# A change to a kernel

A Trainium2 kernel in Tile. Each change is traced through the code before it is run; then its result is given, and at the end why.

## The inputs

From the reference program:

~~~python
D_MODEL = 2048
BATCH = 1
SEQ = 256
DEPTH = 1
D_MIX = D_MODEL
D_FOURIER = D_MIX // 2
N_FOURIER_GROUPS = 4
FOURIER_GROUP = D_FOURIER // N_FOURIER_GROUPS
D_MLSTM = D_MIX - D_FOURIER
N_MLSTM_HEADS = 4
HEAD_V = D_MLSTM // N_MLSTM_HEADS
HEAD_QK = HEAD_V // 2
D_QK = N_MLSTM_HEADS * HEAD_QK
N_GATES = 4 * N_MLSTM_HEADS
D_IN = D_FOURIER + 2 * D_QK + 2 * D_MLSTM + N_GATES
CHUNK = 64
D_FF = 5632
CONV_W = 3
N_MOD = 6
EPS = 1e-6
M_INIT = -1e30
SSM_WIDTH = 1024
SSM_GROUP = 16
SSM_GROUPS = SSM_WIDTH // SSM_GROUP
SSM_STATE = 64
DT_MIN = 1e-3
DT_MAX = 1e-1
N_HEADS = 16
N_KV = 4
HEADS_PER_KV = N_HEADS // N_KV
HEAD_DIM = 64
CMP_LEN = 32
CMP_STRIDE = 16
CMP_HID = 256
SEL_BLOCK = 64
N_SEL = 16
WINDOW = 512
Q_BLOCK = 128
SEL_FORCE = 1e4
NEG_INF = -1e30
N_BUCKETS = 32
MAX_DIST = 1024
Q_COLS = N_HEADS * HEAD_DIM
KV_COLS = N_KV * HEAD_DIM
NSA_GATE_COLS = 3 * N_HEADS
IN_COLS = SSM_WIDTH + Q_COLS + 6 * KV_COLS + NSA_GATE_COLS + 2 * D_MODEL
def setup_inputs(seed=0):
    out = dict(first_inputs(seed))
    for name, value in second_inputs(seed + 1).items():
        if name != "x":
            out[name + "_2"] = value
    return out
def setup_inputs(seed=0):
    import zlib
    import numpy as np
    out = dict(_drawn_inputs(seed))
    spreads = {}
    factors = {'norm1_w': 6.776,
     'mlstm_norm_w': 8.0,
     'norm2_w': 7.417,
     'b_conv': 7.484,
     'ssm_a_re_2': 200.0,
     'cmp_pos_2': 6.415,
     'ffn2_post_g_2': 3.473,
     'ssm_a_im_2': 31.44,
     'ssm_log_dt_2': 33.72,
     'ssm_b_re_2': 43.624,
     'ssm_b_im_2': 43.52,
     'ssm_c_re_2': 43.784,
     'ssm_c_im_2': 43.64}
    for name, (base, spread) in spreads.items():
        noise = np.random.default_rng([zlib.crc32(name.encode()), seed]).standard_normal(out[name].shape)
        drawn = base * np.exp(spread * noise) if base else spread * noise
        out[name] = jnp.asarray(drawn.astype(out[name].dtype))
    for name, factor in factors.items():
        out[name] = (out[name] * factor).astype(out[name].dtype)
    return out
~~~

## The kernel

This version passes the check below. Parts that the changes do not touch are left out, as marked.

~~~python
import math
import numpy as np
import concourse.bass as bass
from concourse import mybir
F32 = mybir.dt.float32
F32R = mybir.dt.float32r
ACT = mybir.ActivationFunctionType
ALU = mybir.AluOpType
PSUM = bass.MemoryType.PSUM
DRAM = bass.MemoryType.DRAM
P = 128
T = 256
D = 2048
KD = D // P
DFF = 5632
KF = DFF // P
EPS = 1e-6
NEG = -1e30
CH = 1024
NW = 15
def _cols(start, count):
    return np.arange(start, start + count)
HEAD_ORDER = [g * 4 + j for j in range(4) for g in range(4)]
PAIRS = [((2 * (m // 4)) * 4 + m % 4, (2 * (m // 4) + 1) * 4 + m % 4) for m in range(8)]
O_U = 0
O_Q = 1024
O_K = 1536
O_V = 2048
O_O = 3072
O_G = 4096
# ... lines 31 to 36 left out
def _tiles(cols, per=4, width=P):
    tiles = [cols[i:i + width] for i in range(0, len(cols), width)]
    return [tiles[i:i + per] for i in range(0, len(tiles), per)]
def _pairs(n_tiles, second):
    out = []
    for i in range(0, n_tiles, 2):
        out.append([_cols(i * P, P), _cols((i + 1) * P, P),
                    second + _cols(i * P, P), second + _cols((i + 1) * P, P)])
    return out
def _singles(n_tiles, second):
    return [[_cols(i * P, P), second + _cols(i * P, P)] for i in range(n_tiles)]
Q_COLS = np.concatenate([np.concatenate([W2_Q + h * 64 + np.arange(64) for h in pr]) for pr in PAIRS])
GN_COLS = np.concatenate([[W2_GN + h * 3 + b for h in HEAD_ORDER] for b in range(3)])
STREAMS = {
# ... lines 51 to 73 left out
def _chunks(kt, widths):
    n = sum(widths)
    kc = max(1, CH // n) if n >= P else kt
    return [(k, min(kc, kt - k)) for k in range(0, kt, kc)]
def _pack(w, kt, groups):
    out = []
    for tiles in groups:
        wg = w[:, np.concatenate(tiles)]
        n = wg.shape[1]
        wg = wg.reshape(kt, P, n)
        for k, kc in _chunks(kt, [len(t) for t in tiles]):
            out.append(wg[k:k + kc].transpose(1, 0, 2).ravel())
    return np.concatenate(out)
def _fm(v):
    return np.ascontiguousarray(np.asarray(v).reshape(-1, P).T)
PARAMS = [("c", 16), ("b_ada", 96), ("norm1_w", 16), ("mlstm_norm_w", 8), ("norm2_w", 16),
# ... lines 90 to 93 left out
POFF = {}
# ... lines 95 to 98 left out
NPAR = _o
def _rel_bucket(dist):
    dist = np.maximum(dist, 0)
    d_f = np.maximum(dist, 1).astype(np.float32)
    large = 16 + (np.log(d_f / np.float32(16)) / np.float32(math.log(64)) * np.float32(16)).astype(np.int32)
    return np.where(dist < 16, dist, np.minimum(large, 31))
# ... lines 105 to 119 left out
    live = (np.arange(T) >= 31).astype(np.float32).reshape(2, P).T
# ... lines 121 to 128 left out
def prepare(inp):
# ... lines 130 to 158 left out
    out["params"] = np.ascontiguousarray(np.concatenate(cols, axis=1))
    bg = a["b_gates"]
    out["bg"] = np.ascontiguousarray(bg.reshape(16, 1))
    for n in ("b_re", "b_im"):
        b = sq(f"ssm_{n}_2").reshape(32, 2, 64, 16)
# ... lines 164 to 184 left out
class Builder:
    def __init__(self, tc, ap, out):
        self.tc = tc
        self.nc = tc.nc
        self.ap = ap
        self.out = out
        self.n = 0
        self.bg = []
        self.nraw = 0
        self.more = None
        self.nlo = 0
        self.more_lo = None
    def name(self, tag):
        self.n += 1
        return f"{tag}_{self.n}"
    def new(self, pool, tag, shape, dtype=F32, bufs=None):
        kw = {} if bufs is None else {"bufs": bufs}
        return pool.tile(list(shape), dtype, tag=tag, name=self.name(tag), **kw)
    def pair(self):
        return self.new(self.p_ring, "r", [P, 2, T], F32R)
    def halves(self, pool, tag, bufs=None):
        left = []
        def take():
            if not left:
                t = self.new(pool, tag, [P, 2, T], F32, bufs)
                left.extend([t[:, 1], t[:, 0]])
            return left.pop()
        return take
    def t1(self, dtype=F32):
        return self.new(self.p_tmp, "t1", [P, T], dtype, 6)
    def t2(self, dtype=F32):
        return self.new(self.p_tmp, "t2", [P, 2, T], dtype, 5)
    def ps(self):
        return self.new(self.p_ps, "ps", [P, 2, T], F32, 8)
    def par(self, name):
        o, w = POFF[name]
        return self.params[:, o:o + w]
    def act(self, out, in_, func, bias=None, scale=None, accum=None):
        kw = {}
        if bias is not None:
            kw["bias"] = bias
        if scale is not None:
            kw["scale"] = scale
        if accum is not None:
            kw["accum_out"] = accum
        return self.nc.scalar.activation(out=out, in_=in_, func=func, **kw)
    def tt(self, out, a, b, op):
        return self.nc.vector.tensor_tensor(out, a, b, op=op)
    def stt(self, out, a, s, b, op0, op1):
        return self.nc.vector.scalar_tensor_tensor(out=out, in0=a, scalar=s, in1=b, op0=op0, op1=op1)
    def ts(self, out, a, s1, s2, op0, op1=None, eng=None):
        kw = {} if op1 is None else {"op1": op1}
        return (eng or self.nc.vector).tensor_scalar(out=out, in0=a, scalar1=s1, scalar2=s2, op0=op0, **kw)
    def split(self, src, hi, lo):
        self.act(hi, src, ACT.Copy)
        self.tt(lo, src, hi.bitcast(F32), ALU.subtract)
    def fold(self, dst, bank):
        self.act(dst, bank[:, 1], ACT.Copy)
        self.tt(dst, bank[:, 0], dst, ALU.add)
        return dst
    def mm(self, out, lhsT, rhs, start, stop, skip=False):
        self.nc.tensor.matmul(out, lhsT, rhs, start=start, stop=stop, skip_group_check=skip)
    def raw(self):
        self.nraw += 1
        if self.more is not None and self.nraw % 3 == 0:
            return self.new(self.more, "wa", [P, CH], F32, 2)
        return self.new(self.p_w, "wr", [P, CH], F32, self.NB[0])
    def chunk(self, src, n):
        raw = self.raw()
        self.nc.sync.dma_start(raw[:, 0:n], src)
        hi = self.new(self.p_w, "wh", [P, CH], F32R, self.NB[1])
        self.nlo += 1
        if self.more_lo is not None and self.nlo % 3 == 0:
            lo = self.new(self.more_lo, "wx", [P, CH], F32R, 1)
        else:
            lo = self.new(self.p_w, "wl", [P, CH], F32R, self.NB[2])
        self.act(hi[:, 0:n], raw[:, 0:n], ACT.Copy)
        self.tt(lo[:, 0:n], raw[:, 0:n], hi[:, 0:n].bitcast(F32), ALU.subtract)
        return hi, lo
# ... lines 264 to 268 left out
        for gi, tiles in enumerate(groups):
# ... lines 270 to 322 left out
    def linear(self, *args, **kw):
        for _ in self.lin_steps(*args, **kw):
            self.background()
    def background(self):
        for item in self.bg:
            item[1] += item[2]
            while item[1] >= 1:
                item[1] -= 1
                next(item[0], None)
    def finish(self):
        for item in self.bg:
            for _ in item[0]:
                pass
        self.bg = []
    def new_stat(self):
        return {"n": 0}
    def add_square(self, st, src, scale=None):
        n = st["n"]
        st["n"] += 1
        if n == 0:
            st["acc"] = self.new(self.p_keep, "acc", [P, T], F32, 2)
            self.act(st["acc"], src, ACT.Square, scale=scale)
            return
        s = self.t1()
        self.act(s, src, ACT.Square, scale=scale)
        if n < 12:
            self.tt(st["acc"], st["acc"], s, ALU.add)
# ... lines 350 to 356 left out
    def add_mean(self, st, sq, first, last):
        self.mm(st["ps"][:, 0], self.ones_d, sq, first, last, True)
    def rsqrt(self, out, mean):
        s = self.t1()
        self.act(s, mean, ACT.Sqrt, bias=self.eps)
        self.nc.vector.reciprocal(out, s)
        return out
    def rstd(self, st):
        return self.rsqrt(self.new(self.p_keep, "rstd", [P, T], F32, 2), st["ps"][:, 0])
    def lazy(self, gen):
        box = []
        def body():
            box.append((yield from gen))
        g = body()
        self.bg.append([g, 0, 1])
        def get():
            for _ in g:
                pass
            return box[0]
        return get
    def warm_sqrt(self):
        s = self.new(self.p_keep, "warm", [P, 1])
        self.tc.keep_in_program_order(self.act(s, self.eps, ACT.Sqrt))
    def ada_part(self, part, dest):
        w = self.ap["w_ada"]
        ps = None
        for half in range(2):
            acc = self.new(self.p_ada, "acc", [P, CH], F32, 1)
            for k in range(KD):
                raw = self.raw()
                o = (((part - 2) * 2 + half) * KD + k) * P * CH
                self.nc.sync.dma_start(raw, w[o:o + P * CH].rearrange("(p n) -> p n", p=P))
                sc = self.silu_c[:, k:k + 1]
                if k == 0:
# ... lines 391 to 401 left out
    def strip_sum(self, bank, g, k, part, first, last):
        sc = self.silu_c[:, k:k + 1].to_broadcast([P, 32])
        self.mm(bank[32 * g:32 * g + 32], sc, part, first, last, True)
    def ada_strips(self, part, dest):
        w = self.ap["w_ada"]
        ps = None
        for half in range(2):
            bank = self.ps().rearrange("p a b -> p (a b)")
            for k in range(0, KD, 2):
                raws = []
                for kk in (k, k + 1):
                    raw = self.raw()
                    o = (((part - 2) * 2 + half) * KD + kk) * P * CH
                    self.nc.sync.dma_start(raw, w[o:o + P * CH].rearrange("(p n) -> p n", p=P))
                    raws.append(raw)
                for i in range(4):
# ... lines 418 to 420 left out
                yield
            acc = self.t2().rearrange("p a b -> p (a b)")
            self.act(acc, bank, ACT.Copy)
            if ps is None:
                ps = self.ps()
            for n in range(8):
                self.mm(ps[:, 0, half * 8 + n:half * 8 + n + 1], acc[:, n % 4 * P:(n % 4 + 1) * P],
                        self.strips[:, n // 4:n // 4 + 1], True, True)
        o, _ = POFF["b_ada"]
        self.tt(dest, ps[:, 0, 0:16], self.params[:, o + part * 16:o + part * 16 + 16], ALU.add)
        yield
    def modulated(self, xs, st, gain, shift):
        r = self.rstd(st)
        hs = []
        for k in range(KD):
            t = self.t1()
            self.stt(t, xs[k], gain[:, k:k + 1], r, ALU.mult, ALU.mult)
            x = self.pair()
            hi, lo = x[:, 0], x[:, 1]
            self.act(hi, t, ACT.Identity, bias=shift[:, k:k + 1])
            self.stt(lo, t, shift[:, k:k + 1], hi.bitcast(F32), ALU.add, ALU.subtract)
            hs.append(x)
        return hs
    def small(self, tag, shape, dtype=F32, bufs=1):
        return self.new(self.p_keep, tag, shape, dtype, bufs)
    def setup(self):
        nc = self.nc
        self.params = self.small("params", [P, NPAR])
        nc.sync.dma_start(self.params, self.ap["params"])
        self.eye = self.small("eye", [P, P])
        nc.sync.dma_start(self.eye, self.ap["eye"])
        self.ones_d = self.small("ones_d", [P, P])
        nc.gpsimd.memset(self.ones_d, 1.0 / D)
        self.ones = self.small("ones", [P, P])
        nc.gpsimd.memset(self.ones, 1.0)
        self.ones_col = self.ones[:, 0:1]
        self.strips = self.small("strips", [P, 3])
        nc.gpsimd.memset(self.strips, 0.0)
        for g in range(4):
            nc.gpsimd.memset(self.strips[32 * g:32 * g + 1, g % 2:g % 2 + 1], 1.0)
            nc.gpsimd.memset(self.strips[32 * g:32 * g + 1, 2:3], 1.0)
        self.eps = self.small("eps", [P, 1])
        nc.gpsimd.memset(self.eps, EPS)
        self.silu_c = self.small("silu_c", [P, KD])
        self.act(self.silu_c, self.par("c"), ACT.Silu)
        self.mod = self.small("mod", [P, 6, KD])
    def block1(self):
        nc, ap = self.nc, self.ap
        tc = self.tc
        xs = []
        with tc.tile_pool(name="mix1", bufs=1, reuse_waits="tile") as pm:
            self.more = pm
            h = []
            M = lambda dtype=F32: self.new(pm, "m", [P, T], dtype, 31)
            res = self.entry(pm, M, xs, h)
            def rest():
                yield from self.ada_strips(2, self.mod[:, 2])
                for part in (4, 3):
                    yield from self.ada_part(part, self.mod[:, part])
            self.ada = [rest(), 0, 1.6]
            self.bg = [self.ada]
            ys = self.mix1(pm, M, h, *res)
            del h
            st = self.new_stat()
            def ev(k, res):
                if k == 11:
                    self.warm_sqrt()
                self.stt(xs[k], res, self.mod[:, 2, k:k + 1], xs[k], ALU.mult, ALU.add)
                self.add_square(st, xs[k])
            self.ada[2] = 1.0
            self.linear("out1", lambda k: ys[k], tile_evac=ev)
            self.finish()
            self.more = None
            del ys
        gain = self.small("gain", [P, KD], bufs=2)
        self.stt(gain, self.mod[:, 4], 1.0, self.par("norm2_w"), ALU.add, ALU.mult)
        h = self.modulated(xs, st, gain, self.mod[:, 3])
        with tc.tile_pool(name="hid1", bufs=22, reuse_waits="tile") as ph:
            self.bg = [[self.ada_part(5, self.mod[:, 5]), 0, 0.25]]
            self.more_lo = ph
            hid = []
            wc = self.par("w_conv")
            bc = self.par("b_conv")
            def conv(dst, src, ch):
                self.act(dst, src, ACT.Identity, scale=wc[:, 88 + ch:89 + ch], bias=bc[:, ch:ch + 1])
                self.stt(dst[:, 1:T], src[:, 0:T - 1], wc[:, ch:ch + 1], dst[:, 1:T], ALU.mult, ALU.add)
                self.stt(dst[:, 0:T - 1], src[:, 1:T], wc[:, 176 + ch:177 + ch], dst[:, 0:T - 1], ALU.mult, ALU.add)
            def ev_up(gi, banks):
                if gi % 2 == 0:
                    self.av = self.t2(), self.t2()
                for n in range(2):
                    t = self.fold(self.t1(), banks[n])
                    conv(self.av[n][:, gi % 2], t, gi + n * KF)
                if gi % 2 == 1:
                    a, v = self.av
                    self.act(a, a, ACT.Silu)
                    hid.append(self.hidden(ph, a, v))
            self.linear("up1", lambda k: h[k], ev_up, wide=True)
            self.finish()
            del h
            self.st1, self.st2 = self.new_stat(), self.new_stat()
            nf = self.par("norm_f_w")
            ng = self.small("gain", [P, KD], bufs=2)
            self.tt(ng, nf, self.par("ffn1_pre_g_2"), ALU.mult)
            nxt = []
            def ev_down(k, res):
                if k == 11:
                    self.warm_sqrt()
                for part in (1, 0):
                    self.stt(xs[k], res[:, part], self.mod[:, 5, k:k + 1], xs[k], ALU.mult, ALU.add)
                x = self.pair()
                hi, lo = x[:, 0], x[:, 1]
                self.act(hi, xs[k], ACT.Copy, scale=ng[:, k:k + 1])
                self.stt(lo, xs[k], ng[:, k:k + 1], hi.bitcast(F32), ALU.mult, ALU.subtract)
                nxt.append(x)
                self.add_square(self.st1, xs[k])
                self.add_square(self.st2, xs[k], scale=nf[:, k:k + 1])
            self.linear("down1", lambda k: hid[k // 2][:, k % 2], tile_evac=ev_down, wide=True)
            self.more_lo = None
        return xs, nxt
    def hidden(self, ph, a, b):
        m = self.t2()
        self.tt(m, a, b, ALU.mult)
        x = self.new(ph, "hh", [P, 2, 2, T], F32R)
        self.split(m, x[:, :, 0], x[:, :, 1])
        return x
    def entry(self, pm, M, xs, h):
# ... lines 548 to 550 left out
        def ev_qk(gi, banks):
            for j in range(8):
                t = M()
                self.act(t, banks[j // 2][:, j % 2], ACT.Copy, scale=float(np.float32(P ** -0.5)) if j < 4 else 1.0)
                qk.append(t)
        def ev_g(gi, banks):
            g = self.t1()
            bg = self.new(pm, "bg", [16, 1])
            nc.sync.dma_start(bg, ap["bg"])
            self.act(g[0:16], banks[0][0:16, 0], ACT.Identity, bias=bg)
            gates.append(g)
        ev_v = self.ev_v(vfm)
# ... lines 563 to 568 left out
        def sums(kp, qt):
            if qt == 0:
                accs[kp] = self.ps().rearrange("p a b -> p (a b)")
            acc = accs[kp]
            raw = self.raw()
            o = (kp * 8 + qt) * P * CH
            nc.sync.dma_start(raw, w[o:o + P * CH].rearrange("(p n) -> p n", p=P))
            for i in range(2):
                rt = qt * 2 + i
                self.strip_sum(acc, rt % 4, rt, raw[:, i * 512:(i + 1) * 512], rt < 4, rt >= KD - 4)
        def total(kp):
            acc = self.t2().rearrange("p a b -> p (a b)")
            self.act(acc, accs[kp], ACT.Copy)
            for e in range(4):
                self.mm(accs[kp][:, e:e + 1], acc[:, e * P:(e + 1) * P], self.strips[:, 2:3], e == 0, True, True)
# ... lines 584 to 599 left out
        for qt in range(8):
            sums(0, qt)
            for k in (2 * qt, 2 * qt + 1):
                x = xhalf()
                nc.sync.dma_start(x, ap["xT"][k])
                xs.append(x)
                self.add_square(st, x)
# ... lines 607 to 626 left out
    def ev_v(self, vfm):
        def ev(gi, banks):
            for b in banks:
                fm = self.t2()
                self.act(fm, b, ACT.Copy)
                vfm.append(fm)
        return ev
    def mix1(self, pm, M, h, qk, vfm, graw):
        nc, ap = self.nc, self.ap
        new = self.new
        act_h = lambda k: h[k]
        hm = []
        ml = self.mlstm(pm, qk, vfm, graw, hm)
        self.bg.append([ml, 0, 1])
        dh, dl = new(pm, "dh", [P, 2, 2, T], F32R), new(pm, "dl", [P, 2, 2, T], F32R)
        for i in range(2):
            raw = new(self.p_w, "wr", [P, CH], F32, self.NB[0])
            nc.sync.dma_start(raw[:, 0:2 * T], ap["dft"][:, i].rearrange("p a b -> p (a b)"))
            r = raw[:, 0:2 * T].rearrange("p (a b) -> p a b", a=2)
            self.split(r, dh[:, i], dl[:, i])
        self.linear("vb_in", act_h, self.ev_v(vfm))
        uf = []
        def ev_u(gi, banks):
            for j in range(4):
                hi, lo = M(F32R), M(F32R)
                self.split(banks[j // 2][:, j % 2], hi, lo)
                uf.append((hi, lo))
        self.linear("u_in", act_h, ev_u)
        ys = []
        def fourier():
            st = {}
            def first(g):
                for s in range(2):
# ... lines 660 to 669 left out
                    self.split(ps[:, 0], ah[:, 0], al[:, 0])
                    self.act(ah[:, 1], ps[:, 1], ACT.Copy, scale=-1.0)
                    self.stt(al[:, 1], ps[:, 1], -1.0, ah[:, 1].bitcast(F32), ALU.mult, ALU.subtract)
                    st[g, s] = ah, al
# ... lines 674 to 688 left out
            for g in range(5):
# ... lines 690 to 694 left out
                yield
        self.bg.append([fourier(), 0, 1])
        yo = []
        def ev_o(gi, banks):
            for _ in ml:
                pass
            for b in range(2):
                hd = gi * 2 + b
                o = self.t2()
                self.act(o, banks[b], ACT.Sigmoid)
                self.tt(o, o, hm[hd], ALU.mult)
                for i in range(2):
                    x = self.pair()
                    self.split(o[:, i], x[:, 0], x[:, 1])
                    yo.append(x)
        self.linear("o_in", act_h, ev_o)
        for item in self.bg[1:]:
            for _ in item[0]:
                pass
        del self.bg[1:]
        return ys + yo
    def mlstm(self, pm, qk, vfm, graw, hm):
        nc, ap = self.nc, self.ap
        new = self.new
        R = 36
        row = lambda: new(pm, "row", [R, T], F32, 5)
        gsel = new(pm, "gsel", [16, 2, R])
        nc.sync.dma_start(gsel.rearrange("p a b -> p (a b)"), ap["gsel"])
        ps = self.ps()
        for i in range(2):
            self.mm(ps[0:R, i], gsel[:, i], graw[0:16], i == 0, True, True)
        ig, f, e, lf = row(), row(), row(), row()
        self.act(ig, ps[0:R, 0], ACT.Copy)
        self.act(f, ps[0:R, 1], ACT.Copy)
        self.act(e, f, ACT.Abs)
        self.act(e, e, ACT.Exp, scale=-1.0)
        self.act(e, e, ACT.Ln, bias=self.ones[0:R, 0:1])
        self.stt(lf, f, 0.0, e, ALU.min, ALU.subtract)
# ... lines 733 to 744 left out
        self.tt(s, fc, mrow, ALU.add)
        self.act(erow, s, ACT.Exp, scale=-1.0)
        pick = new(pm, "pick", [P, 2 * R - 1])
        nc.gpsimd.memset(pick, 0.0)
# ... lines 749 to 759 left out
        held = {}
        def turn_v(hd):
            fm = vfm[hd]
            ps = self.ps().rearrange("p a (b c) -> p (a b) c", c=P)
            v = new(pm, "vh", [P, 2, T], F32, 7)
            for t in range(2):
                for i in range(2):
                    nc.tensor.transpose(ps[:, t * 2 + i], fm[:, i, t * P:(t + 1) * P], self.eye)
            nc.vector.tensor_copy(v.rearrange("p a b -> p (a b)"), ps.rearrange("p a b -> p (a b)"))
            vt[hd] = v
        def products(hd):
            ps = self.ps()
            for t in range(2):
                self.mm(ps[:, t], qk[4 + hd][:, t * P:(t + 1) * P], qk[hd], t == 0, True, True)
            s = self.t2()
            self.act(s, ps, ACT.Copy)
            held["s", hd] = s
        def weights(hd, d):
# ... lines 778 to 781 left out
            for t in range(2):
                lo, hi = spans[d][t]
                x = pt[:, t, lo:hi]
                self.act(x, mb[:, lo:hi], ACT.Relu, bias=nacol[:, t, r:r + 1])
                self.act(x, x, ACT.Exp, scale=-1.0)
                dg = pt[:, t, t * P:(t + 1) * P]
                sg = 1 if d == 0 else -1
# ... lines 789 to 792 left out
        def denominators(hd, d, first, last):
            r = d * 32 + hd
            pt = held["p", hd, d]
            if first:
                held["den"] = self.ps()[0:R, 0]
            den = held["den"]
            for n, t in enumerate(orders[d]):
                lo, hi = spans[d][t]
                self.mm(den[:, lo:hi], pick[:, R - 1 - r:2 * R - 1 - r], pt[:, t, lo:hi],
                        first and n == 0, last and n == 1, True)
        def inverse():
            dn = row()
            self.act(dn, held["den"], ACT.Abs)
            self.tt(dn, dn, erow, ALU.max)
            rd = new(pm, "rd", [R, T], F32, 2)
            nc.vector.reciprocal(rd, dn)
            self.rows_out(1 + held["pair"], rd)
# ... lines 810 to 825 left out
        def square(hd):
            sq = self.t2()
            self.act(sq, hm[hd], ACT.Square)
            if hd == 0:
                held["ss"] = self.ps()[0:4, 0]
            for i in range(2):
                self.mm(held["ss"], pick[:, R - 1 - hd:R + 3 - hd], sq[:, i], hd == 0 and i == 0, hd == 3 and i == 1, True)
# ... lines 833 to 864 left out
        rs = row()
        self.act(rs[0:4], held["ss"], ACT.Sqrt, bias=self.eps[0:4], scale=1.0 / T)
        rr = row()
        nc.vector.reciprocal(rr[0:4], rs[0:4])
# ... lines 869 to 878 left out
    def rows_out(self, n, rows, n_rows=36):
        self.nc.gpsimd.dma_start(self.d_rows[n, 0:n_rows], rows[0:n_rows])
    def row_in(self, n, r):
        t = self.t1()
        d = self.d_rows[n, r]
        self.nc.gpsimd.dma_start(t, bass.AP(tensor=d.tensor, offset=d.offset, ap=[[0, P], [1, T]]))
        return t
    def s5_tables(self, pool):
        halves = []
        def slot():
            if not halves:
                t = self.new(pool, "hh", [P, 4, T])
                halves.extend(t[:, i] for i in range(4))
            return halves.pop()
        nc, ap = self.nc, self.ap
        par = self.par
        NS = 32
        pvs = slot().rearrange("p (n j) -> p n j", j=NS), slot().rearrange("p (n j) -> p n j", j=NS)
        count = iter(range(16))
        def pv():
            n = next(count)
            return pvs[n // 8][:, n % 8]
# ... lines 901 to 916 left out
        def reduce_angle(dst, src, n):
            self.ts(n, src, 1.0 / two_pi, None, ALU.mult)
            self.ts(n, n, magic, None, ALU.add)
            self.ts(n, n, magic, None, ALU.subtract)
            self.stt(dst, n, -c1, src, ALU.mult, ALU.add)
            self.stt(dst, n, -c2, dst, ALU.mult, ALU.add)
            self.stt(dst, n, -c3, dst, ALU.mult, ALU.add)
        n1 = pv()
        r = pv()
        reduce_angle(r, th, n1)
        ph, nl = lv(), lv()
        for k in range(8):
            self.ts(ph[:, k], r, float(2 ** k), None, ALU.mult)
        reduce_angle(ph, ph, nl)
        yield
        sn, cs = lv(), lv()
        lim_half = float(np.float32(1.5707963))
        self.ts(ph, ph, 0.5, None, ALU.mult)
        self.ts(ph, ph, lim_half, -lim_half, ALU.min, ALU.max)
        self.act(sn, ph, ACT.Sin)
        self.act(cs, ph, ACT.Abs)
        self.act(cs, cs, ACT.Sin, scale=-1.0, bias=self.half_pi)
        e_re, e_im = lv(), lv()
        s2 = lv()
# ... lines 941 to 943 left out
        yield
        nre, nim, den, t2, cre, cim = pv(), pv(), pv(), pv(), pv(), pv()
        t = pv()
        self.stt(t, s2[:, 0], -2.0, mag, ALU.mult, ALU.mult)
        self.stt(nre, mag, -1.0, t, ALU.add, ALU.add)
        self.tt(nim, e_im[:, 0], mag, ALU.mult)
        self.tt(den, lre, lre, ALU.mult)
        self.tt(t2, lim, lim, ALU.mult)
        self.tt(den, den, t2, ALU.add)
        nc.vector.reciprocal(den, den)
        self.tt(cre, nre, lre, ALU.mult)
        self.tt(t2, nim, lim, ALU.mult)
        self.tt(cre, cre, t2, ALU.add)
        self.tt(cre, cre, den, ALU.mult)
        self.tt(cim, nim, lre, ALU.mult)
        self.tt(t2, nre, lim, ALU.mult)
        self.tt(cim, cim, t2, ALU.subtract)
        self.tt(cim, cim, den, ALU.mult)
        yield
        bt = self.d_bt
        for n in range(4):
            q = slice(n * 8, n * 8 + 8)
            bb = lambda: slot().rearrange("p (a b) -> p a b", b=32)
            br, bi = bb(), bb()
            nc.sync.dma_start(br.rearrange("p a b -> p (a b)"), ap["b_re"][:, n * 256:(n + 1) * 256])
            nc.sync.dma_start(bi.rearrange("p a b -> p (a b)"), ap["b_im"][:, n * 256:(n + 1) * 256])
            cr = cre[:, q].unsqueeze(2).to_broadcast([P, 8, 32])
            ci = cim[:, q].unsqueeze(2).to_broadcast([P, 8, 32])
            u, v, w = bb(), bb(), bb()
            self.tt(u, br, cr, ALU.mult)
            self.tt(v, bi, ci, ALU.mult)
            self.tt(u, u, v, ALU.subtract)
            self.tt(v, bi, cr, ALU.mult)
            self.tt(w, br, ci, ALU.mult)
            self.tt(v, v, w, ALU.add)
            ps = self.ps().rearrange("p a (b c) -> p a b c", c=P)
            for i, s in enumerate((u, v)):
                for b in range(2):
                    nc.tensor.transpose(ps[:, i, b], s[:, b * 4:b * 4 + 4].rearrange("p a b -> p (a b)"), self.eye)
            st = self.t2()
            nc.vector.tensor_copy(st.rearrange("p a b -> p (a b)"), ps.rearrange("p a b c -> p (a b c)"))
            nc.sync.dma_start(bt[:, :, n * 256:(n + 1) * 256], st)
            yield
        fine, coarse = [], []
        for dst, k0 in ((fine, 0), (coarse, 4)):
            for half in range(2):
                tr, ti = (slot().rearrange("p (j t) -> p j t", t=16) for _ in range(2))
                nc.gpsimd.memset(tr[:, :, 0:1], 1.0)
                nc.gpsimd.memset(ti[:, :, 0:1], 0.0)
                for k in range(4):
                    w = 2 ** k
                    js = slice(half * 16, half * 16 + 16)
                    er = e_re[:, k0 + k, js].unsqueeze(2).to_broadcast([P, 16, w])
                    ei = e_im[:, k0 + k, js].unsqueeze(2).to_broadcast([P, 16, w])
                    u, v = (self.t1().rearrange("p (j t) -> p j t", t=16)[:, :, 0:w] for _ in range(2))
                    self.cmul(tr[:, :, w:2 * w], ti[:, :, w:2 * w], tr[:, :, 0:w], ti[:, :, 0:w], er, ei, u, v)
                dst.append((tr, ti))
                yield
        for j in range(NS):
            tab = self.t2()
            tr, ti = (tab[:, i].rearrange("p (a b) -> p a b", b=16) for i in range(2))
            fr, fi = (x[:, j % 16].unsqueeze(1).to_broadcast([P, 16, 16]) for x in fine[j // 16])
            gr, gi = (x[:, j % 16].unsqueeze(2).to_broadcast([P, 16, 16]) for x in coarse[j // 16])
            u, v = (self.t1().rearrange("p (a b) -> p a b", b=16) for _ in range(2))
            self.cmul(tr, ti, fr, fi, gr, gi, u, v)
            nc.sync.dma_start(self.d_tab[j], tab)
            yield
    def cmul(self, out_r, out_i, ar, ai, br, bi, u, v):
        self.tt(u, ar, br, ALU.mult)
        self.tt(v, ai, bi, ALU.mult)
        self.tt(out_r, u, v, ALU.subtract)
        self.tt(u, ar, bi, ALU.mult)
        self.tt(v, ai, br, ALU.mult)
        self.tt(out_i, u, v, ALU.add)
    def ffn(self, up, down, h, act, rstd, post, next_gain, last=False, extra=None):
        tc = self.tc
        gp = self.small("gain", [P, KD], bufs=2)
        self.ts(gp, self.par(post), 0.5, None, ALU.mult)
        with tc.tile_pool(name="hid_" + up, bufs=22, reuse_waits="tile") as ph:
            hid = []
            self.more_lo = ph
            if extra is not None:
                self.bg.append([extra(ph), 0, 0.25])
            def ev_up(gi, banks):
                if gi % 2 == 0:
                    self.gu = self.t2(), self.t2()
                for n in range(2):
                    self.fold(self.gu[n][:, gi % 2], banks[n])
                if gi % 2 == 1:
                    g, u = self.gu
                    rb = rstd().unsqueeze(1).to_broadcast([P, 2, T])
                    self.tt(g, g, rb, ALU.mult)
                    self.act(g, g, ACT.Silu)
                    self.tt(u, u, rb, ALU.mult)
                    hid.append(self.hidden(ph, g, u))
            self.linear(up, lambda k: act[k], ev_up, wide=True)
            self.finish()
            act.clear()
            fs = []
            st = self.new_stat()
            fhalf = self.halves(self.p_ring, "r")
            def ev_down(k, res):
                if k == 11:
                    self.warm_sqrt()
                f = self.fold(fhalf(), res)
                self.add_square(st, f)
                fs.append(f)
            self.linear(down, lambda k: hid[k // 2][:, k % 2], tile_evac=ev_down, wide=True)
            self.more_lo = None
        return self.post_norm(fs, st, gp, h, next_gain, last)
    def post_norm(self, fs, st, gp, h, next_gain, last=False):
        def normed(t, k):
            if gp is None:
                self.tt(t, fs[k], r, ALU.mult)
            else:
                self.stt(t, fs[k], gp[:, k:k + 1], r, ALU.mult, ALU.mult)
        r = self.rstd(st)
        nxt = []
        st = self.new_stat()
        if last:
            with self.tc.manual_schedule(engines={mybir.EngineType.DVE, mybir.EngineType.Pool}):
                for m in range(KD // 2):
                    t = self.t2()
                    for i in (1, 0):
                        normed(t[:, i], 2 * m + i)
                        eng = self.nc.vector if i == 0 else self.nc.gpsimd
                        eng.tensor_tensor(t[:, i], t[:, i], h[2 * m + i], op=ALU.add)
                    self.nc.sync.dma_start(self.out[2 * m:2 * m + 2].rearrange("a p t -> p a t"), t)
            return None
        def one(k):
            t = self.t1()
            normed(t, k)
            self.tt(h[k], h[k], t, ALU.add)
            g = self.par(next_gain)[:, k:k + 1]
            x = self.pair()
            hi, lo = x[:, 0], x[:, 1]
            self.act(hi, h[k], ACT.Copy, scale=g)
            self.stt(lo, h[k], g, hi.bitcast(F32), ALU.mult, ALU.subtract)
            nxt.append(x)
# ... lines 1083 to 1088 left out
        def stats():
            for k in range(KD):
                self.add_square(st, h[k])
                if k % 3 == 2:
                    yield
            return self.rstd(st)
        return nxt, self.lazy(stats())
    def block2(self, xs, act):
# ... lines 1097 to 1113 left out
        h = xs
        u, r = self.ffn("up2", "down2", h, act, r12, "ffn1_post_g_2", "mix_pre_g_2", extra=self.s5_tables)
        u, r = self.mix2(h, u, r)
        self.ffn("up3", "down3", h, u, r, "ffn2_post_g_2", None, last=True)
    def mix2(self, h, us, rstd):
        nc, ap, tc = self.nc, self.ap, self.tc
        new = self.new
        with tc.tile_pool(name="mix2", bufs=1, reuse_waits="tile") as pm:
            M = lambda dtype=F32: new(pm, "m", [P, T], dtype, 47)
            act_u = lambda k: us[k]
            u = []
            def ev_u(gi, banks):
                for j in range(4):
                    t = M()
                    self.tt(t, banks[j // 2][:, j % 2], rstd(), ALU.mult)
                    u.append(t)
# ... lines 1130 to 1132 left out
            def more_s5():
                for y in ygen:
                    if y is not None:
                        ys.append(y)
                    yield
            s5 = more_s5()
            self.bg.append([s5, 0, 0.48])
            kv = []
            def ev_kv(gi, banks):
                for j in range(4):
                    t = M()
                    self.tt(t, banks[j // 2][:, j % 2], rstd(), ALU.mult)
                    kv.append(t)
            self.linear("kv_in2", act_u, ev_kv)
            q = []
            def ev_q(gi, banks):
                for j in range(4):
                    t = M()
                    self.stt(t, banks[j // 2][:, j % 2], 0.125, rstd(), ALU.mult, ALU.mult)
                    q.append(t)
            self.linear("q_in2", act_u, ev_q)
            gates = new(pm, "gates", [P, 2, 48])
            def ev_gn(gi, banks):
                t = self.t1()
                self.tt(t[0:48], banks[0][0:48, 0], rstd()[0:48], ALU.mult)
                self.act(t[0:48], t[0:48], ACT.Sigmoid)
                ps = self.ps()
                for s in range(2):
                    nc.tensor.transpose(ps[:, s, 0:48], t[0:48, s * P:(s + 1) * P], self.eye[0:48, 0:48])
                nc.vector.tensor_copy(gates, ps[:, :, 0:48])
# ... lines 1163 to 1166 left out
            def ev_sig(name):
                def ev(gi, banks):
                    for b in range(2):
                        t = self.t2()
                        self.tt(t, banks[b], rstd().unsqueeze(1).to_broadcast([P, 2, T]), ALU.mult)
                        for i in range(2):
                            o = M()
                            self.act(o, t[:, i], ACT.Sigmoid)
                            sig[name, gi * 4 + b * 2 + i] = o
                return ev
            self.bg.append([nsa, 0, 0.75])
            self.linear("ga_in2", act_u, ev_sig("a"))
            for _ in s5:
                pass
            ya = []
            def ev_glu(gi, banks):
                s = self.t2()
                self.act(s, banks[1], ACT.Sigmoid)
                self.tt(s, s, banks[0], ALU.mult)
                for i in range(2):
                    k = gi * 2 + i
                    a = sig.pop(("a", k))
                    self.tt(a, a, s[:, i], ALU.mult)
                    ya.append(a)
            self.linear("glu2", lambda k: ys[k], ev_glu)
            self.linear("gb_in2", act_u, ev_sig("b"))
            self.finish()
            us.clear()
            mixed = []
            def ev_o(gi, banks):
                for j in range(4):
                    k = gi * 4 + j
                    b = sig.pop(("b", k))
                    self.tt(b, b, banks[j // 2][:, j % 2], ALU.mult)
                    self.tt(b, b, ya[k], ALU.add)
                    x = self.pair()
                    self.split(b, x[:, 0], x[:, 1])
                    mixed.append(x)
            self.linear("o2", lambda k: onsa[k], ev_o)
            ya.clear()
            fs = []
            st = self.new_stat()
            pg = self.par("mix_post_g_2")
            def ev_out(k, res):
                if k == 11:
                    self.warm_sqrt()
                f = M()
                self.ts(f, res, pg[:, k:k + 1], None, ALU.mult)
                self.add_square(st, res)
                fs.append(f)
            self.linear("out2", lambda k: mixed[k], tile_evac=ev_out)
            mixed.clear()
            return self.post_norm(fs, st, None, h, "ffn2_pre_g_2")
    def s5(self, pm, M, u):
        nc = self.nc
        new = self.new
        sw = lambda a: a[:, ::-1]
        tiles = {}
        def load(c):
            t = new(pm, "w", [P, 2, 2, P], F32, NW)
            bt, cc = t[:, 0], t[:, 1]
            nc.sync.dma_start(bt, self.d_bt[:, :, c * P:(c + 1) * P])
            nc.sync.dma_start(cc[:, 0], self.ap["c_re"][:, c * P:(c + 1) * P])
            nc.sync.dma_start(cc[:, 1], self.ap["c_im"][:, c * P:(c + 1) * P])
            nc.gpsimd.tensor_scalar(out=cc[:, 1], in0=cc[:, 1], scalar1=-1.0, scalar2=None, op0=ALU.mult)
            tiles[c] = bt, cc
        def load_tab(j):
            tab = new(pm, "tab", [P, 3, T], F32, 2)
            nc.sync.dma_start(tab[:, 0:2], self.d_tab[j])
            self.act(tab[:, 2], tab[:, 1], ACT.Copy, scale=-1.0)
            tiles["t", j] = tab
        def inputs(j0):
            c = j0 // 4
            bt = tiles[c][0]
            bus = [self.ps(), self.ps()]
            for k in range(2):
                for n in range(2):
                    sl = slice(32 * (j0 % 4 + n), 32 * (j0 % 4 + n) + 32)
                    self.mm(bus[n][:, k], bt[sl, k], u[c][sl], True, True)
            tiles["bu"] = bus
        def states(j):
            bu = tiles["bu"][j % 2]
            tab = tiles.pop(("t", j))
            cs = tab[:, 0:1].to_broadcast([P, 2, T])
            p, r = new(pm, "w", [P, 2, T], F32, NW), new(pm, "w", [P, 2, T], F32, NW)
            self.tt(p, bu, cs, ALU.mult)
            self.tt(r, sw(bu), tab[:, 1:3], ALU.mult)
            self.tt(p, p, r, ALU.add)
            z = new(pm, "w", [P, 2, T], F32, NW)
            mg = self.mag[:, j:j + 1].to_broadcast([P, T])
            for k in range(2):
                nc.vector.tensor_tensor_scan(z[:, k], mg, p[:, k], 0.0, op0=ALU.mult, op1=ALU.add)
            x, r = new(pm, "w", [P, 2, T], F32, NW), new(pm, "w", [P, 2, T], F32, NW)
            self.tt(x, z, cs, ALU.mult)
            self.tt(r, sw(z), tab[:, 2:0:-1], ALU.mult)
            self.tt(x, x, r, ALU.add)
            tiles["x", j] = x
        def outputs(c):
            psy, cc = self.ps()[:, 0], tiles[c][1]
            xs = [tiles.pop(("x", 4 * c + i)) for i in range(4)]
            for k in range(2):
                for i in range(4):
                    sl = slice(32 * i, 32 * i + 32)
                    self.mm(psy[sl], cc[:, k, sl], xs[i][:, k], k == 0, k == 1, True)
            y = self.t1()
            d = self.par("ssm_d_2")
            self.stt(y, u[c], d[:, c:c + 1], psy, ALU.mult, ALU.add)
            self.act(y, y, ACT.Gelu_apprx_tanh)
            hi, lo = M(F32R), M(F32R)
            self.split(y, hi, lo)
            return hi, lo
        load(0)
        load_tab(0)
        load_tab(1)
        for j in range(34):
            if j % 4 == 2 and j < 30:
                load(j // 4 + 1)
# ... lines 1284 to 1290 left out
    def nsa(self, pm, M, q, kv, gates, onsa):
        nc, ap = self.nc, self.ap
        new = self.new
        kc, vc, ks, vs, kw, vw = (kv[2 * n:2 * n + 2] for n in range(6))
        rel = new(pm, "rel", [P, 64])
        nc.sync.dma_start(rel, ap["rel"])
        oh = self.t1()
        nc.sync.dma_start(oh[0:32], ap["oh"])
        ps = self.ps()
        self.mm(ps[0:16, 0], rel[0:32, 0:16], oh[0:32], True, True)
        rt = self.t2()
        nc.vector.memset(rt[0:16, 0], NEG)
        nc.vector.tensor_copy(rt[0:16, 1], ps[0:16, 0])
        nc.sync.dma_start(self.d_rel, rt[0:16])
        cmask = new(pm, "cmask", [P, 2, 16])
        nc.sync.dma_start(cmask.rearrange("p a b -> p (a b)"), ap["cmask"])
        live = new(pm, "live", [P, 2])
        nc.sync.dma_start(live, ap["live"])
        biasc = new(pm, "biasc", [P, 2, 16, 16])
        ohc = self.raw()
        nc.sync.dma_start(ohc, ap["ohc"])
        for t in range(2):
            ps = self.ps()[:, 0]
# ... lines 1314 to 1330 left out
        for which, raw in (("k", kc), ("v", vc)):
# ... lines 1332 to 1335 left out
            for t in range(2):
                nc.sync.dma_start(sw[64:128, t], raw[t][0:64])
                nc.sync.dma_start(sw[0:64, t], raw[t][64:128])
            yield
            for half in range(2):
                y, yh, yl = (self.t2(dt).rearrange("p a b -> p (a b)")[:, 0:480].rearrange("p (l c) -> p l c", c=60)
                             for dt in (F32, F32R, F32R))
                for odd in range(2):
# ... lines 1344 to 1367 left out
            w2 = new(pm, "w2", [P, 2, 64])
            nc.sync.dma_start(w2.rearrange("p a b -> p (a b)"), ap["cw2_" + which])
            ps = self.ps()
            if which == "k":
# ... lines 1372 to 1375 left out
            else:
# ... lines 1377 to 1380 left out
                for g in range(4):
                    self.act(vcm[32 * g:32 * g + 15], ps[32 * g:32 * g + 15, 0, 0:64], ACT.Copy)
        pct = [new(pm, "pct", [P, T], F32, 4) for _ in range(4)]
        for t in range(2):
# ... lines 1385 to 1402 left out
            self.stt(sm, gates[:, t, 0:16], live[:, t:t + 1], sm, ALU.mult, ALU.mult)
            pc = self.t2().rearrange("p a (b c) -> p (a b) c", c=32)
            nc.gpsimd.memset(pc, 0.0)
            self.tt(pc[:, :, 0:15], s[:, :, 0:15], sm.unsqueeze(2).to_broadcast([P, 16, 15]), ALU.mult)
# ... lines 1407 to 1411 left out
            for j in range(4):
                self.act(pct[j][:, sl], tp[:, j], ACT.Copy)
        yield
        units = [(m, br) for m in range(8) for br in range(2)]
        halves = slice(0, 64), slice(64, 128)
        held = {}
        def scores(n):
# ... lines 1419 to 1421 left out
            if br == 0:
                held["bias"] = []
                for hi in heads:
                    bias = new(pm, "w", [P, 3, P], F32, NW)
                    nc.sync.dma_start(bias[:, 0], self.hankel(hi, P))
                    nc.sync.dma_start(bias[:, 1:3].rearrange("p a b -> p (a b)"), self.hankel(hi, T))
                    held["bias"].append(bias)
            pss = [self.ps().rearrange("p a (b c) -> p (a b) c", c=P) for _ in range(2)]
# ... lines 1430 to 1434 left out
        def weights(br, hi, ps, bias):
# ... lines 1436 to 1448 left out
            self.tt(sm, sm, gates[:, :, 16 * (br + 1) + hi], ALU.mult)
            self.act(s[:, 0:2], s[:, 0:2], ACT.Copy, scale=sm[:, 1:2])
            self.act(s[:, 2], s[:, 2], ACT.Copy, scale=sm[:, 0:1])
            return s
        def turn(n):
            pts = []
            for s in held.pop(("s", n)):
                tp = self.ps().rearrange("p a (b c) -> p (a b) c", c=P)
                for b, src in enumerate((2, 0, 1)):
                    nc.tensor.transpose(tp[:, b], s[:, src], self.eye)
                pt = new(pm, "w", [P, 3, P], F32, NW)
                self.act(pt, tp[:, 0:3], ACT.Copy)
                pts.append(pt)
            held["p", n] = pts
        def values(n):
            m, br = units[n]
            g0 = 2 * (m // 4)
            if br == 0:
                held["o"] = self.ps()[:, 0]
                for a, ds in enumerate(halves):
                    gs = slice(32 * (g0 + a), 32 * (g0 + a) + 15)
                    self.mm(held["o"][ds], vcm[gs], pct[m % 4][gs], True, False, True)
            o, pts, vt = held["o"], held.pop(("p", n)), vts[br]
            cols = [slice((g0 + a) * 64, (g0 + a) * 64 + 64) for a in range(2)]
            for ds, gc, pt in zip(halves, cols, pts):
                self.mm(o[ds], vt[:, 0, gc], pt[:, 0:2].rearrange("p a b -> p (a b)"), False, False, True)
            for ds, gc, pt in zip(halves, cols, pts):
                self.mm(o[ds, P:T], vt[:, 1, gc], pt[:, 2], False, br == 1, True)
            if br == 1:
                hi, lo = M(F32R), M(F32R)
                self.split(o, hi, lo)
                onsa.append((hi, lo))
        for n in range(len(units) + 3):
            if n >= 3:
                values(n - 3)
            if n < len(units):
                scores(n)
            yield
            if 2 <= n < len(units) + 2:
                turn(n - 2)
            yield
    def hankel(self, head, n):
        d = self.d_rel[head, 0]
        return bass.AP(tensor=d.tensor, offset=d.offset + T - 127, ap=[[1, P], [1, n]])
    NB = (4, 3, 2)
    def run(self):
        tc = self.tc
        with tc.tile_pool(name="keep", bufs=1) as self.p_keep, \
                tc.tile_pool(name="ring", bufs=25) as self.p_ring, \
                tc.tile_pool(name="weights", bufs=3) as self.p_w, \
                tc.tile_pool(name="tmp", bufs=1) as self.p_tmp, \
                tc.tile_pool(name="dram", bufs=1, space=DRAM) as p_d, \
                tc.tile_pool(name="ps", bufs=1, space=PSUM) as self.p_ps:
            self.d_tab = p_d.tile([32, P, 2, T], F32, name="d_tab")
            self.d_bt = p_d.tile([P, 2, 1024], F32, name="d_bt")
            self.d_rows = p_d.tile([4, 36, T], F32, name="d_rows")
            self.d_rel = p_d.tile([16, 2, T], F32, name="d_rel")
            self.setup()
            self.half_pi = self.small("half_pi", [P, 1])
            self.nc.gpsimd.memset(self.half_pi, math.pi / 2)
            with tc.tile_pool(name="ada", bufs=1) as self.p_ada:
                xs, act = self.block1()
            self.block2(xs, act)
def program(tc, aps, out):
    Builder(tc, aps, out).run()
def kernel(**inputs):
    import concourse.bacc as _bacc
    import concourse.tile as _tile
    from concourse.bass_utils import run_bass_kernel_spmd as _run
    nc = _bacc.Bacc("TRN2", target_bir_lowering=False, num_devices=1)
    data = prepare(inputs)
    arrays, aps = {}, {}
    for name, a in data.items():
        a = np.ascontiguousarray(a)
        arrays[f"in_{name}"] = a
        aps[name] = nc.dram_tensor(f"in_{name}", a.shape, mybir.dt.from_np(a.dtype), kind="ExternalInput").ap()
    out = nc.dram_tensor("out_0", (KD, P, T), F32, kind="ExternalOutput").ap()
    with _tile.TileContext(nc, schedule_with_timeline_sim=True) as tc:
        program(tc, aps, out)
    r = _run(nc, [arrays], core_ids=[0])
    y = np.asarray(r.results[0]["out_0"]).reshape(D, T)
    return np.ascontiguousarray(y.T).reshape(1, T, D)
~~~

## The check

Each version is built for the chip and then run in the instruction-level simulator with its race detector on. The run must end, and the outputs must be finite and agree with the reference within bounds. A version can fail by a data race, a semaphore race, a deadlock, NaN or inf, wrong values, a read of memory that it has not written, or a refusal by the build. The simulator fills memory that was never written with NaN and refuses most reads of bytes that still belong to an earlier tile. Tile gives a tile its slot at its first write; tiles of one tag take their slots in the order in which the code first writes them, while other ready work may be reordered; a deadlock over slots is found when the kernel is built. The race detector takes semaphore waits and drains, with what follows from them, as order. Queue order serves between TensorE's matmuls and transposes, except in the row-tile case below; on another engine it does not order a compute instruction's write after an earlier compute instruction's read, whatever the distance. It also counts as data races, when nothing orders them, two engines on one PSUM bank and 32-partition quadrant, reads included; two matmuls from different row tiles of one tiling mode into one bank and quadrant; and two Pool instructions in which different Q7 cores both read or both write the same 16 partitions, the cores being counted from each operand's start partition. A wait on an engine's compute instruction covers its earlier compute instructions. Most reads of SBUF or PSUM bytes last written under another tensor's name are refused, padding included.

## Change 1, to the kernel above

~~~diff
--- before.py
+++ after.py
@@ -469,7 +469,7 @@
         tc = self.tc
         xs = []
         with tc.tile_pool(name="mix1", bufs=1, reuse_waits="tile") as pm:
-            self.more = pm
+            self.more = self.more_lo = pm
             h = []
             M = lambda dtype=F32: self.new(pm, "m", [P, T], dtype, 31)
             res = self.entry(pm, M, xs, h)
@@ -490,7 +490,7 @@
             self.ada[2] = 1.0
             self.linear("out1", lambda k: ys[k], tile_evac=ev)
             self.finish()
-            self.more = None
+            self.more = self.more_lo = None
             del ys
         gain = self.small("gain", [P, KD], bufs=2)
         self.stt(gain, self.mod[:, 4], 1.0, self.par("norm2_w"), ALU.add, ALU.mult)
@@ -1000,13 +1000,14 @@
                 dst.append((tr, ti))
                 yield
         for j in range(NS):
-            tab = self.t2()
+            tab = self.new(pool, "hh", [P, 4, T])
             tr, ti = (tab[:, i].rearrange("p (a b) -> p a b", b=16) for i in range(2))
             fr, fi = (x[:, j % 16].unsqueeze(1).to_broadcast([P, 16, 16]) for x in fine[j // 16])
             gr, gi = (x[:, j % 16].unsqueeze(2).to_broadcast([P, 16, 16]) for x in coarse[j // 16])
             u, v = (self.t1().rearrange("p (a b) -> p a b", b=16) for _ in range(2))
             self.cmul(tr, ti, fr, fi, gr, gi, u, v)
-            nc.sync.dma_start(self.d_tab[j], tab)
+            self.act(tab[:, 2], tab[:, 1], ACT.Copy, scale=-1.0)
+            nc.sync.dma_start(self.d_tab[j], tab[:, 0:3])
             yield
     def cmul(self, out_r, out_i, ar, ai, br, bi, u, v):
         self.tt(u, ar, br, ALU.mult)
@@ -1232,8 +1233,7 @@
             tiles[c] = bt, cc
         def load_tab(j):
             tab = new(pm, "tab", [P, 3, T], F32, 2)
-            nc.sync.dma_start(tab[:, 0:2], self.d_tab[j])
-            self.act(tab[:, 2], tab[:, 1], ACT.Copy, scale=-1.0)
+            nc.sync.dma_start(tab, self.d_tab[j])
             tiles["t", j] = tab
         def inputs(j0):
             c = j0 // 4
@@ -1499,7 +1499,7 @@
                 tc.tile_pool(name="tmp", bufs=1) as self.p_tmp, \
                 tc.tile_pool(name="dram", bufs=1, space=DRAM) as p_d, \
                 tc.tile_pool(name="ps", bufs=1, space=PSUM) as self.p_ps:
-            self.d_tab = p_d.tile([32, P, 2, T], F32, name="d_tab")
+            self.d_tab = p_d.tile([32, P, 3, T], F32, name="d_tab")
             self.d_bt = p_d.tile([P, 2, 1024], F32, name="d_bt")
             self.d_rows = p_d.tile([4, 36, T], F32, name="d_rows")
             self.d_rel = p_d.tile([16, 2, T], F32, name="d_rel")
~~~

### Trace

1. The hunks, in order.
- Hunk 1 (block1): `self.more_lo = pm` inside `mix1`, so `chunk` takes some `lo` tiles from tag "wx" of `pm`.
- Hunk 2: `more_lo` is reset to None after `finish()`.
- Hunk 3 (s5_tables): `tab` moves from tag "t2" [P,2,T] to tag "hh" of `pool`, [P,4,T].
- Also in hunk 3: a new ScalarE negation `tab[:,1]` into `tab[:,2]`; the store sends `tab[:, 0:3]`.
- Hunk 4 (load_tab): one DMA fills all 3 planes; the negation is removed.
- Hunk 5: DRAM tile `d_tab` becomes [32,P,3,T].

2. Tag "wx" in `pm`: slot cycle? `self.nlo % 3 == 0` picks `new(self.more_lo, "wx", [P, CH], F32R, 1)`. Chunks 1, 2 take "wl" (2 slots), chunk 3 "wx", chunks 4, 5 "wl", chunk 6 "wx". Before, chunk 3 waited for the release of chunk 1's `lo`; now chunk 4 waits for chunk 1, and chunk 6 for chunk 3. Every wait reaches three chunks back instead of two, which is looser. The write `self.tt(lo[:, 0:n], ...)` precedes any reader. `nlo` counts regardless of `more_lo`, so later phases keep their pattern. `finish()` and the reset both run inside the `with`, so no "wx" tile is made after the pool closes.

3. Space for "wx": is there room during block1? The tile is 1024×4 = 4 KiB per partition. Outer pools, in KiB: ring 25×2 = 50; weights (4+3+2)×4 = 36; tmp 6×1+5×2 = 16; ada "acc" 4; total 106, plus keep. Keep, in bytes: acc 2048, rstd 2048, eye/ones_d/ones 1536, mod 384, gain 128, silu_c 64, small columns about 130, params 4×NPAR. Printed widths give 152 columns, `w_conv` 264, `b_conv` 88, and the later gain vectors over 100: about 2.4 KiB or more. Keep is roughly 9 KiB.

4. Compare the passing phases. hid1: 22×4 + wx 4 = 92, plus 106, plus keep ≈ 207 KiB. The Trainium skill's page "SBUF — State Buffer" gives about 208 KiB usable per partition after the descriptor scratch, so the passing kernel sits near the limit. The pool `mix1` therefore has about 92 to 93 KiB. Printed tags: "m" 31744 B, "wa" 8192, dh+dl 8192, "row" 5120, "vh" 14336, "rd" 2048, gsel 288, pick 284, bg 32: 70236 B, about 68.6 KiB. With wx: 74332 B. The tags of `xhalf`, `hm`, `pt` and the Fourier `ah`/`al` are in left-out lines (entry, first, weights, mlstm), so the total cannot be formed. `xs` outlives `pm`, so it cannot sit there. The printed part leaves about 19 KiB; no refusal follows from printed lines, but the margin is unverified.

5. Tag "hh": enough slots? The pool is `hid_up2`, `bufs=22`; [P,4,T] float32 is 4 KiB, the size of `hidden`'s [P,2,2,T], so no growth. `slot()` calls: pvs 2; `lv()` printed uses ph, nl, sn, cs, e_re, e_im, s2 (7, its definition left out); the b loop 4×5 = 20; fine/coarse 8. That is about 37 quarters, 10 tiles. Calls 30 to 37 (fine/coarse) lie in tiles 8 to 10, live until j=31; earlier tiles are released after their last read.

6. Interleaving with `hid`. All 22 `hid` tiles stay live until "down2", so the tables must finish before the last ones are written. "up2" has 44 groups, each 16 k-tiles; with two 128-wide tiles `_chunks` gives kc = 1024//256 = 4, so 4 chunks per group, 176 chunks. The step count of `lin_steps` is left out. Yields: 3 printed + 4 + 4 + 32 = 43 or slightly more. At rate 0.25, one step per chunk gives only 44 advances over the whole linear.

7. Step 6 tested against the passing code. At that pace the j loop would end near group 43, with 21 `hid` tiles written and fine/coarse holding 3 tiles: 24 > 22, a deadlock in the passing kernel. So its steps are finer, and at j=31 at most 19 `hid` tiles exist. The new `tab` needs one more slot: it deadlocks only if exactly 19 exist. With twice the steps, j=0 falls near group 6 (3 hid) and j=31 near group 22 (11 hid + 3 + 1 = 15). Each `tab` is released by its own store, which waits on no later tile. Later `hid` tiles reuse released slots and write both halves through `split`.

8. Contents of `tab`. `cmul` writes plane 0 (`out_r`) and plane 1 (`out_i`) in full, 16×16 = 256; the activation writes plane 2; plane 3 is unwritten and `tab[:, 0:3]` excludes it. ScalarE Copy with an immediate scale on SBUF float32 is the same form as the removed one. VectorE write, ScalarE read and the DMA are ordered by Tile's dependencies on one tile. Its ScalarE neighbours, the `chunk` and `fold` copies, touch other tiles.

9. Load. `d_tab[j]` is [P,3,T], 3072 contiguous bytes per partition, matching `tab` [P,3,T]; j=0 and j=31 are in range. `states` reads `tab[:, 1:3]` (sin, −sin) and `tab[:, 2:0:-1]`, as before, with identical values. The removed activation carried a wait on the load; `states` now depends on the DMA directly.

10. Weighing. Values, shapes and coverage hold. Two risks rest on unseen lines: SBUF room for wx (refusal, met first) and the "hh" slot count (deadlock). Neither follows from printed code. The riskiest new access is the store of the partly written "hh" tile, closed by `tab[:, 0:3]` after the write to `tab[:, 2]`. The forecast is a pass, with moderate confidence.

Verdict before the run: it passes the check (chance of passing: 60 in 100).

### Result

The version deadlocked.

~~~text
DeadlockException: Deadlock detected!
Tile t1_2779_16493 (needed by I-16495, InstTensorTensor from kernel.py::232) is waiting for a slot of tag 't1' of pool 'tmp' (bufs=6); all of that tag's slots are held by t1_2722_16166, t1_2723_16167, t1_2741_16273, t1_2742_16274, t1_2760_16386, t1_2761_16387.
Tile hh_2721_16165 (needed by I-16170, InstTensorTensor from kernel.py::232) is waiting for a slot of tag 'hh' of pool 'hid_up2' (bufs=22); all of that tag's slots are held by hh_2003_11990, hh_2037_12213, hh_2075_12445, hh_2110_12654, hh_2114_12678, hh_2153_12901, hh_2163_12945, hh_2202_13168, hh_2212_13212, hh_2250_13432, hh_2288_13652, hh_2326_13872, hh_2364_14092, hh_2402_14312, hh_2440_14532, hh_2478_14752, hh_2516_14972, hh_2554_15192, hh_2592_15412, hh_2630_15632, hh_2668_15852, hh_2706_16072.
Tile wr_2876_17101 (needed by I-17102, InstDMACopy from kernel.py::254) is waiting for a slot of tag 'wr' of pool 'weights' (bufs=4); all of that tag's slots are held by wr_2864_17013, wr_2867_17035, wr_2870_17057, wr_2873_17079.
Tile wh_2868_17037 (needed by I-17039, InstActivation from kernel.py::230) is waiting for a slot of tag 'wh' of pool 'weights' (bufs=3); all of that tag's slots are held by wh_2851_16937, wh_2854_16959, wh_2865_17015.
Tile wl_2866_17016 (needed by I-17018, InstTensorTensor from kernel.py::232) is waiting for a slot of tag 'wl' of pool 'weights' (bufs=2); all of that tag's slots are held by wl_2852_16938, wl_2855_16960.
If the tiles on a line above must be live at the same time, raise bufs= for their tag or give some of them another tag.
  line 1526, in kernel: with _tile.TileContext(nc, schedule_with_timeline_sim=True) as tc:
~~~

## Trying a fix

Tag "hh" of pool `hid_up2` is full when `hh_2721`, a `tab` of `s5_tables`, needs a slot. Of the 22 holders, the run from `hh_2250` to `hh_2706` steps by 38 and gives 13 `hidden` tiles. The name spacing before it most likely splits into six more and three table tiles. The lists `fine` and `coarse` keep the latter until the generator ends, and `hid` keeps the 19 until "down2". This is the case that step 7 named but placed at 15 tiles. The blocked tab steps keep all six "t1" slots in their `u` and `v`. The line `tab = self.new(pool, "hh", [P, 4, T])` set it off. The repair can take `tab` out of "hh" yet still store the negated plane; `u`, finished after `cmul`, can carry it without another tile.

~~~diff
--- before.py
+++ after.py
@@ -1001,5 +1001,5 @@
                 yield
         for j in range(NS):
-            tab = self.new(pool, "hh", [P, 4, T])
+            tab = self.t2()
             tr, ti = (tab[:, i].rearrange("p (a b) -> p a b", b=16) for i in range(2))
             fr, fi = (x[:, j % 16].unsqueeze(1).to_broadcast([P, 16, 16]) for x in fine[j // 16])
@@ -1007,6 +1007,7 @@
             u, v = (self.t1().rearrange("p (a b) -> p a b", b=16) for _ in range(2))
             self.cmul(tr, ti, fr, fi, gr, gi, u, v)
-            self.act(tab[:, 2], tab[:, 1], ACT.Copy, scale=-1.0)
-            nc.sync.dma_start(self.d_tab[j], tab[:, 0:3])
+            self.act(u, ti, ACT.Copy, scale=-1.0)
+            nc.sync.dma_start(self.d_tab[j, :, 0:2], tab)
+            nc.sync.dma_start(self.d_tab[j, :, 2], u.rearrange("p a b -> p (a b)"))
             yield
     def cmul(self, out_r, out_i, ar, ai, br, bi, u, v):
~~~

The "hh" and "t2" demand returns to that of the passing kernel, so no tab waits behind the hidden tiles. Each step still makes two "t1" tiles; `u` now lasts until its store, which waits on no later tile. Both stores together fill all three planes that `load_tab` reads. The remaining risks are SBUF room for "wx" in `mix1`, where left-out tags count, and a second fault behind this deadlock. A pass is likelier. Chance of passing: 82 in 100.

The patched version passed the check.

The run confirms that taking `tab` out of "hh" ends this deadlock and that both stores fill the planes; the patched version was not run on a chip. The split into 19 and three holders rests on left-out lines and stays likely. The patch cures the fault and keeps the precomputed negation. It gives up the single store, and `u` now lives until its own store. A separate tag for `tab` would also serve if space allows.

## Why change 1 failed

A tile waits while all `bufs` slots of its tag are held, as the message says. The "hh" holders are freed only by "down2" or by the end of the table loop, which itself needs the next `tab`. Before the change that tile had tag "t2", so the last trips could likely run ahead of a waiting `hidden` tile and free the tables. The room for "wx" was no fault: the patched version passes with it.

On a chip. The build stops while the instructions are being ordered, so no program exists and nothing reaches a chip.

The trace in hindsight. Step 6 had the likely pace: "one step per chunk gives only 44 advances". Step 7 discarded it with "24 > 22, a deadlock in the passing kernel. So its steps are finer". It assumed that the j loop stays behind a waiting `hid` tile. The old line `tab = self.t2()` shows another tag, and Tile may reorder ready work across tags, so 24 > 22 proved no deadlock there. "At most 19 `hid` tiles" at j=31 and "twice the steps" were therefore unfounded: at this pace 21 precede j=31 in the code. "Only if exactly 19" should read "19 or more before the last `tab`".

The yields of `lin_steps` are left out, so the pace could not be proved before the run. The message bears out step 6's pace: `t1_2722`, `t1_2741`, `t1_2760` and `t1_2779`, each the `u` of one `tab` step, lie 19 names apart, half of the 38 between `hidden` tiles. One such tile is made per two groups, so there is one table step per group. Step 10 left the slot risk open but still forecast a pass.

To carry over. When a short-lived tile moves into a tag whose slots fill with long-lived tiles, count that tag's holders where the last such new tile is first written, at the slowest pace the code allows. That the old code passed does not bound the count if the tile had another tag there and could run ahead.
